# A change to a kernel

A Trainium2 kernel in raw Bass. Each change is traced through the code before it is run; then its result is given, and at the end why.

## The inputs

From the reference program:

~~~python
D_MODEL = 1024
BATCH = 1
SEQ = 512
DEPTH = 2
PLE_DIM = 256
N_EVEN = (DEPTH + 1) // 2
N_ODD = DEPTH // 2
RG_WIDTH = 512
RG_BLOCKS = 8
RG_BLOCK = RG_WIDTH // RG_BLOCKS
RG_CONV = 4
RG_C = 8.0
ML_HEADS = 4
ML_HEAD_DIM = 128
ML_WIDTH = ML_HEADS * ML_HEAD_DIM
ML_CONV = 4
ML_CHUNK = 64
HY_IN = 2 * RG_WIDTH + 4 * ML_WIDTH + 2 * ML_HEADS
HY_MIX = RG_WIDTH + ML_WIDTH
AT_HEADS = 16
AT_KV_HEADS = 4
AT_HEAD_DIM = 64
WINDOW = 128
ROPE_THETA = 10000.0
AT_QKV = (AT_HEADS + 2 * AT_KV_HEADS) * AT_HEAD_DIM
FF_DIM = 3 * D_MODEL
FF_CONV = 3
EPS = 1e-6
N_MIXERS = 4
MACARON_W = 0.5
D_FF = 2816
ROPE_BASE = 10000.0
REL_BUCKETS = 32
REL_MAX_DIST = 128
MLA_HEADS = 16
MLA_Q_RANK = 384
MLA_KV_RANK = 256
MLA_NOPE = 64
MLA_ROPE = 32
MLA_V = 64
MLA_Q_BLOCK = 128
RWKV_HEAD = 64
RWKV_HEADS = D_MODEL // RWKV_HEAD
RWKV_DECAY_LORA = 64
RWKV_A_LORA = 64
RWKV_GATE_LORA = 160
RWKV_GN_EPS = 64e-5
MOBA_HEADS = 16
MOBA_HEAD_DIM = D_MODEL // MOBA_HEADS
MOBA_BLOCK = 256
def setup_inputs(seed=0):
    out = dict(first_inputs(seed))
    for name, value in second_inputs(seed + 1).items():
        if name != "x":
            out[name + "_2"] = value
    return out
def setup_inputs(seed=0):
    import zlib
    import numpy as np
    out = dict(_drawn_inputs(seed))
    spreads = {}
    factors = {'norm_ple': 4.528,
     'rg_b_a': 8.0,
     'rg_b_x': 8.0,
     'ml_conv_b': 6.232,
     'at_q_norm': 8.0,
     'at_k_norm': 8.0,
     'at_sinks': 4.555,
     'ff_conv_b': 3.777,
     'mla_q_norm_2': 8.0,
     'mla_kv_norm_2': 4.984,
     'rwkv_wd1_2': 5.166,
     'rwkv_wd2_2': 4.75,
     'rwkv_a0_2': 4.839,
     'rwkv_gn_w_2': 12.382,
     'rwkv_gn_b_2': 29.003,
     'rwkv_k_k_2': 2.773,
     'rwkv_r_k_2': 3.326}
    for name, (base, spread) in spreads.items():
        noise = np.random.default_rng([zlib.crc32(name.encode()), seed]).standard_normal(out[name].shape)
        drawn = base * np.exp(spread * noise) if base else spread * noise
        out[name] = jnp.asarray(drawn.astype(out[name].dtype))
    for name, factor in factors.items():
        out[name] = (out[name] * factor).astype(out[name].dtype)
    return out
~~~

## The kernel

This version passes the check below. Parts that the changes do not touch are left out, as marked.

~~~python
from contextlib import ExitStack
import numpy as np
import concourse.bass as bass
from concourse import mybir
F32 = mybir.dt.float32
I32 = mybir.dt.int32
ALU = mybir.AluOpType
ACT = mybir.ActivationFunctionType
AX = mybir.AxisListType.X
P = 128
T = 512
NB = T // P
DB = 1024 // P
# ... lines 14 to 20 left out
LORA_G = 160
DECAY = float(np.exp(-0.5))
# ... lines 23 to 62 left out
stage("rw", 0, 36 * 16, 0)
# ... lines 64 to 74 left out
AT = starts()
# ... lines 76 to 89 left out
CONSTS = {"ident": 128, "ones": 128, "halves": 128, "turn": 128, "turn_mla": 128, "upto": 128,
          "before_t": 128, "before": 128, "level": 7 * 128, "level0_t": 128, "sel": 512,
# ... lines 92 to 96 left out
def constants():
# ... lines 98 to 113 left out
    c["level"] = np.concatenate([((i[:, None] >> n) % 2 == 1) * ((i[None, :] >> n) == (i[:, None] >> n) - 1)
                                 for n in range(7)], axis=1) * 1.0
    c["level0_t"] = c["level"][:, :P].T
# ... lines 117 to 127 left out
def build(nc, io):
    with ExitStack() as ctx:
        def sb(name, *shape):
            return ctx.enter_context(nc.sbuf_tensor(name, [P, *shape], F32))
        names = {}
        def S(name):
            if name not in names:
                names[name] = ctx.enter_context(nc.semaphore(name))
            return names[name]
        X = sb("residual", DB, T)
        H = sb("normed", DB, T)
        A = sb("area_a", 24, T)
        B = sb("area_b", 24, T)
        ring = sb("weight_ring", RING, TILE * P)
        TM = sb("temporary", 4, T)
        SQ = sb("squares", 2, T)
        RB = sb("rstd", T)
        PT = sb("per_layer_input", 2, T)
        RW = sb("rwkv_matrices", 5, T)
        V = sb("vector_columns", NV, 1)
        C = sb("constant_matrices", NC)
        MODS = sb("modulations", 144, 1)
# ... lines 150 to 155 stand in the diff
        def const(name, j=0, n=P):
            return C[:, CAT[name] + j * n:CAT[name] + (j + 1) * n]
        product_full, small_full = S("product_full"), S("small_full")
        product_done = [S(f"product_done{b}") for b in range(4)]
        small_done = [S(f"small_done{b}") for b in range(4)]
        def pbank(m):
            return bank[m % 4]
        def sbank(s):
            return bank[4 + s % 4]
        def full(eng, m, more=0):
# ... lines 166 to 168 left out
        def sfull(eng, s):
            eng.wait_ge(small_full, s + 1)
        def sdone(eng, s):
            eng.wait_ge(small_done[s % 4], s // 4 + 1)
# ... lines 173 to 185 left out
        for u in range(32 + LAG + 1):
            for what, v in (("scores", u), ("turned", u - LAG), ("output", u - LAG - 1)):
                if 0 <= v < 32:
                    AT_ORDER[what, v] = len(AT_ORDER)
        def at_small(what, v):
            return AT["at"][1] + AT_ORDER[what, v]
        def at_in_small(what, b):
            s = AT["at_in"][1]
            return s + ((2 * b - 1 if b else 0) if what == "sum" else 2 * b + 2 - (b == 11))
        MLA_ORDER = {}
        MLAG = 3
        for u in range(16 * NB + MLAG):
            if u < 16 * NB:
                MLA_ORDER["scores", u] = len(MLA_ORDER)
            if u >= MLAG:
                MLA_ORDER["turned", u - MLAG] = len(MLA_ORDER)
                if (u - MLAG) % NB == NB - 1:
                    MLA_ORDER["output", (u - MLAG) // NB] = len(MLA_ORDER)
# ... lines 204 to 210 stand in the diff
        LOW = SC[:, 0:512]
        U = SC[:, 512:768].rearrange("p (b v) -> p b v", v=64)
        GROW = SC[:, 768:1026].rearrange("p (b t) -> p b t", t=129)
# ... lines 214 to 231 stand in the diff
            tiles = io["weights"]
            for n in range(6):
                if n >= RING:
                    sp.wait_ge(tile_used, n - RING + 1)
                sp.dma_start(ring[:, n % RING, :], tiles[n]).then_inc(landed[n % RING], 16)
            with sp.Fori(1, TILES // 6) as i:
                for n in range(6):
                    sp.wait_ge(tile_used, i * 6 + (n - RING + 1))
                    sp.dma_start(ring[:, n % RING, :], tiles[i * 6 + n]).then_inc(landed[n % RING], 16)
            for n in range(TILES // 6 * 6, TILES):
# ... lines 242 to 247 left out
        def _(po):
# ... lines 249 to 252 left out
            po.dma_start(RW[:, 0, :], io["v_bias"]).then_inc(S("v_bias_landed"), 16)
            po.dma_start(PT[:, :, :], io["p"][0]).then_inc(S("p0_landed"), 16)
            for h in range(4):
                for j in range(NB):
                    po.wait_ge(S("ml_exp"), 4 * h + j + 1)
                    w = B[:, 12 + 4 * (h % 2) + j, j * P:(j + 1) * P]
                    po.tensor_tensor(w, w, const("upto"), ALU.mult).then_inc(S("ml_masked"), 1)
# ... lines 260 to 267 left out
            po.tensor_copy(B[64:96, 0:16, :], B[64:96, 21:22, :].to_broadcast([32, 16, T]))\
                .then_inc(S("mla_keys_spread"), 1)
        @block.tensor
        def _(pe):
            at = {"m": 0, "s": 0, "w": 0, "free_inc": False, "turn": 0}
            def mm(out, lhsT, rhs, start, stop, inc=None):
                i = pe.matmul(out, lhsT, rhs, start=start, stop=stop)
                if inc is not None:
                    i.then_inc(inc, 1)
                elif at["free_inc"]:
                    i.then_inc(tile_used, 1)
                    at["free_inc"] = False
# ... lines 280 to 293 left out
            def small():
                s = at["s"]
                at["s"] += 1
                if s >= 4:
                    pe.wait_ge(small_done[s % 4], s // 4)
                return s
# ... lines 300 to 309 left out
            def norm_sum(n):
                begin(f"norm{n}")
                s = small()
                for k in range(DB):
                    pe.wait_ge(S("square_ready"), DB * n + k + 1)
                    mm(sbank(s)[:, :], const("ones"), SQ[:, k % 2, :], k == 0, k == DB - 1,
                       small_full if k == DB - 1 else S("square_used"))
            def project(rhs, kb, ready, cols=P, rows=P, rounds=0):
                m = product(rounds)
                for k in range(kb):
                    ready(k)
                    mm(pbank(m)[0:cols, :], weight()[0:rows, 0:cols], rhs(k)[0:rows, :], k == 0, k == kb - 1,
# ... lines 322 to 409 left out
            i.then_inc(small_full, 1)
# ... lines 411 to 461 left out
            for u in range(32 + LAG + 1):
                if u < 32:
                    n, g, half = u // 8, u // 2 % 4, u % 2
                    rows = slice(64 * half, 64 * half + 64)
# ... lines 466 to 470 left out
                if 0 <= u - LAG < 32:
# ... lines 472 to 478 left out
                    i.then_inc(small_full, 1)
# ... lines 480 to 507 left out
            for j0, n in ((0, 3), (3, 2)):
                s = small()
                for j in range(n):
                    pe.wait_ge(S("mla_square"), j0 + j + 1)
                    mm(sbank(s)[:, :], const("ones"), SQ[:, (j0 + j) % 2, :], j == 0, j == n - 1,
                       small_full if j == n - 1 else S("mla_square_used"))
            s = small()
            done(pe, AT["mla_in"][0] + 5)
            mm(sbank(s)[:, :], const("turn_mla"), B[:, 21, :], True, True, small_full)
            begin("mla_q")
            for j in range(17):
# ... lines 519 to 521 left out
                if j >= 1:
                    s = small()
                    done(pe, AT["mla_q"][0] + j - 1)
                    mm(sbank(s)[0:96, :], const("turn_mla")[0:96, 0:96], A[0:96, j - 1, :], True, True, small_full)
            begin("mla_k")
            pe.wait_ge(S("mla_normed"), 5)
            for j in range(8):
                w = weight(2)
                for e in range(2):
                    m = product()
                    for k in range(2):
                        mm(pbank(m)[0:64, :], w[:, k * P + 64 * e:k * P + 64 * e + 64], B[:, 19 + k, :], k == 0, k == 1,
                           product_full if k == 1 else None)
            begin("mla_v")
            for half in range(2):
                token_major(lambda k: B[:, 19 + k, :], 2, T, settled)
# ... lines 538 to 544 left out
            for u in range(16 * NB + MLAG):
                if u < 16 * NB:
                    hd, n = u // NB, u % NB
                    s = small()
                    mm(sbank(s)[:, 0:(n + 1) * P], A[0:96, hd, n * P:(n + 1) * P], B[0:96, hd, 0:(n + 1) * P], True, True,
                       small_full)
                if u >= MLAG:
                    v = u - MLAG
                    hd, n = v // NB, v % NB
                    s = small()
                    pe.wait_ge(S("mla_probs"), v + 1)
                    for b in range(n + 1):
                        i = pe.transpose(sbank(s)[:, b * P:(b + 1) * P], TM[:, v % 4, b * P:(b + 1) * P], const("ident"))
                    i.then_inc(small_full, 1)
                    if n == NB - 1:
                        o = small()
                        for j in range(NB):
                            sdone(pe, mla_small("turned", v - 3 + j))
                        rows = slice(64 * (hd % 2), 64 * (hd % 2) + 64)
                        for b in range(NB):
                            mm(sbank(o)[rows, b * P:], A[:, 16 + 2 * b + hd // 8, hd % 8 * 64:hd % 8 * 64 + 64],
                               B[:, 16 + 4 * (hd % 2) + b, b * P:], b == 0, b == NB - 1,
                               small_full if b == NB - 1 else None)
            begin("mla_out")
            sdone(pe, mla_small("output", 14))
            sdone(pe, mla_small("output", 15))
# ... lines 571 to 586 left out
            for n in range(2):
                done(pe, m0 + n)
                for j in range(8):
                    project(lambda k: TM[:, n, :], 1, settled, rows=64)
            begin("rw_prep")
            for j in range(DB):
                s = small()
                pe.wait_ge(S("kk_square"), j + 1)
                mm(sbank(s)[:, :], const("halves"), SQ[:, j % 2, :], True, True, small_full)
                s = small()
# ... lines 597 to 611 stand in the diff
                        x = A[:, 16 + 2 * g + b, c * P:(c + 1) * P] if j else scaled[:, 4 + b, :]
                        t = pe.transpose(sbank(s)[:, b * P:(b + 1) * P], x, const("ident"))
                    t.then_inc(small_full, 1)
                def z(half):
                    s = small()
                    pe.wait_ge(S("rw_start"), i + 1)
                    sdone(pe, rw_small(i, "turned", 1))
                    sdone(pe, rw_small(i, "matrix", 4 + half))
                    rows = slice(64 * half, 64 * half + 64)
                    for b in range(2):
                        o = sbank(s)[:, 64 * b:64 * b + 64]
                        mm(o, scaled[rows, b, :], START[rows, b, :], True, False)
# ... lines 624 to 631 stand in the diff
                    if lv:
                        sdone(pe, rw_small(i, "inv", lv - 1))
                    for e in range(4):
                        q = slice(e * P, (e + 1) * P)
                        mm(sbank(s)[:, q], RW[:, 1, q], INV[:, q], True, True, small_full if e == 3 else None)
                    for what, j in FILL[lv]:
                        fill[what](j)
                    sdone(pe, s)
                    if lv:
                        sdone(pe, rw_small(i, "invt", lv - 1))
                    if lv < 5:
                        x = small()
                        for e in range(4):
                            q = slice(e * P, (e + 1) * P)
                            mm(sbank(x)[:, q], INVT[:, q], LOW[:, q], True, True, small_full if e == 3 else None)
                    x = small()
# ... lines 648 to 653 stand in the diff
                    sdone(pe, rw_small(i, "z", half))
# ... lines 655 to 661 stand in the diff
                    s = small()
                    rows = slice(64 * half, 64 * half + 64)
                    for b in range(2):
# ... lines 665 to 673 stand in the diff
                    rows = slice(64 * half, 64 * half + 64)
                    for b in range(2):
                        o = sbank(s)[rows, 64 * b:64 * b + 64]
                        mm(o, tok[:, b, rows], U[:, 2 * half + b, :], True, False)
                        mm(o, tok[:, 2 + b, rows], tok[:, 4 + b, rows], False, True, small_full if b else None)
            begin("rw_g")
            for half in range(2):
                for i in range(12, 16):
                    sdone(pe, rw_small(i, "y", half))
            for j in range(DB):
                s = small()
                mm(sbank(s)[:, :], const("halves"), A[:, j, :], True, True, small_full)
                m = product()
                for k in range(2):
                    rows = P if k == 0 else LORA_G - P
                    mm(pbank(m)[:, :], weight()[0:rows, :], PT[0:rows, k, :], k == 0, k == 1, product_full if k else None)
                s = small()
                pe.wait_ge(S("gn_square"), j + 1)
                mm(sbank(s)[:, :], const("halves"), SQ[:, j % 2, :], True, True, small_full)
# ... lines 693 to 702 left out
        def _(act):
            count = {"n": 0}
            def a(out, in_, func, **kw):
                return act.activation(out, in_, func, **kw)
            def own(i):
                count["n"] += 1
                i.then_inc(S("scalar_step"), 1)
                act.wait_ge(S("scalar_step"), count["n"])
            def took(i, m):
                i.then_inc(product_done[m % 4], 1)
            def stook(i, s):
                i.then_inc(small_done[s % 4], 1)
            def norm(n):
# ... lines 716 to 722 left out
                sfull(act, s)
                stook(a(RB[:, :], sbank(s)[:, :], ACT.Sqrt, scale=1 / 1024, bias=vec("eps", 0)), s)
            def up_conv(n, layer):
# ... lines 726 to 728 left out
                with act.Fori(0, 4) as i:
                    for j in range(6):
# ... lines 731 to 733 left out
                        a(TM[:, j % 2, :], pbank(m)[:, :], ACT.Identity, scale=w(i * 6 + j),
# ... lines 735 to 747 left out
            a(SM[:, 80:88], V[:, VAT["c"]:VAT["c"] + 8, 0], ACT.Silu).then_inc(S("c_act"), 1)
            norm(0)
            lam = V[:, VAT["rg_lambda"]:VAT["rg_lambda"] + 4, 0]
            own(a(SM[:, 0:4], lam, ACT.Abs))
            own(a(SM[:, 4:8], SM[:, 0:4], ACT.Exp, scale=-1.0))
            act.wait_ge(S("lambda_one_plus"), 1)
            a(SM[:, 12:16], SM[:, 8:12], ACT.Ln).then_inc(S("lambda_log"), 1)
# ... lines 755 to 786 left out
            a(B[:, 0:4, :], B[:, 8:12, :], ACT.Exp, scale=-1.0).then_inc(S("rg_a"), 1)
            a(B[:, 16:20, :], B[:, 8:12, :], ACT.Tanh).then_inc(S("rg_tanh"), 1)
            act.wait_ge(S("rg_ratio"), 1)
            a(B[:, 16:20, :], B[:, 16:20, :], ACT.Sqrt, scale=2.0).then_inc(S("rg_root"), 1)
# ... lines 791 to 799 left out
            for hd in range(4):
                for j in range(NB):
                    w = B[:, 12 + 4 * (hd % 2) + j, j * P:]
                    act.wait_ge(S("ml_exponent"), 4 * hd + j + 1)
                    a(w, w, ACT.Exp).then_inc(S("ml_exp"), 1)
# ... lines 805 to 833 left out
            for u in range(32 + LAG):
                if u < 32:
                    act.wait_ge(S("at_minus_max"), u + 1)
                    n, g, half = u // 8, u // 2 % 4, u % 2
                    for e in range(2):
                        o = 2 * (u % 4) + e
                        p = TM[:, u % 4, 256 * e + (0 if n else 128):256 * e + 256]
                        a(p, p, ACT.Exp, bias=SM[:, o:o + 1], accum_out=SM[:, 8 + o:9 + o]).then_inc(S("at_exp"), 1)
                        a(SM[:, 16 + o:17 + o], vec("at_sinks", 4 * g + 2 * e + half), ACT.Exp,
                          bias=SM[:, o:o + 1]).then_inc(S("at_exp"), 1)
                if 0 <= u - LAG + 1 < 32:
                    v = u - LAG + 1
                    s = at_small("turned", v)
                    sfull(act, s)
                    for e in range(2):
                        cols = slice(256 * e + (0 if v >= 8 else 128), 256 * e + 256)
                        i = a(B[:, 12 + v % 4, cols], sbank(s)[:, cols], ACT.Identity)
                    stook(i, s)
                if u >= LAG:
# ... lines 853 to 855 left out
                    sfull(act, s)
                    rows = slice(64 * half, 64 * half + 64)
                    stook(a(B[rows, 4 + 2 * g:6 + 2 * g, n * P:(n + 1) * P],
                            sbank(s)[rows, 0:256].rearrange("p (e t) -> p e t", e=2), ACT.Identity), s)
# ... lines 860 to 881 left out
            for j in range(5):
                if j in (2, 3):
                    act.wait_ge(S("mla_square_used"), j - 1)
                if j == 4:
                    sfull(act, s0)
                done(act, m0 + j)
                a(SQ[:, j % 2, :], B[:, 16 + j, :], ACT.Square).then_inc(S("mla_square"), 1)
            for j, width in ((0, 384), (1, 256)):
                sfull(act, s0 + j)
                stook(a(TM[:, j, :], sbank(s0 + j)[:, :], ACT.Sqrt, scale=1 / width, bias=vec("eps", 0)), s0 + j)
# ... lines 892 to 899 left out
            for u in range(16 * NB + MLAG - 1):
                if u < 16 * NB:
# ... lines 902 to 904 left out
                    a(p, p, ACT.Exp, bias=SM[:, o:o + 1], accum_out=SM[:, 4 + o:5 + o]).then_inc(S("mla_exp"), 1)
# ... lines 906 to 910 left out
                sfull(act, s)
                if v >= 8 and n == 0:
                    sfull(act, mla_small("output", hd - 2))
                stook(a(B[:, 16 + 4 * (hd % 2):17 + 4 * (hd % 2) + n, n * P:(n + 1) * P],
                        sbank(s)[:, 0:(n + 1) * P].rearrange("p (b t) -> p b t", t=P), ACT.Identity), s)
                if n == NB - 1:
                    s = mla_small("output", hd)
                    rows = slice(64 * (hd % 2), 64 * (hd % 2) + 64)
                    sfull(act, s)
                    stook(a(H[rows, hd // 2, :], sbank(s)[rows, :], ACT.Identity), s)
# ... lines 921 to 929 left out
            for j, (out, rows, func) in enumerate(((TM[0:64, 0, :], 64, ACT.Tanh), (TM[0:64, 1, :], 64, ACT.Identity),
# ... lines 931 to 933 left out
                took(a(out, pbank(m)[0:rows, :], func), m)
            for n, (first, name) in enumerate(((16, "rwkv_w0"), (8, "rwkv_a0"))):
                for j in range(DB):
                    m = m0 + 28 + 8 * n + j
                    full(act, m)
                    took(a(B[:, first + j, :], pbank(m)[:, :], ACT.Sigmoid, bias=vec(name, j)), m)
            s0 = AT["rw_prep"][1]
            for j in range(DB):
                act.wait_ge(S("kk_raw"), j + 1)
                if j >= 2:
                    sfull(act, s0 + 2 * (j - 2))
# ... lines 945 to 958 stand in the diff
                s = rw_small(i, "turned", 0)
                sfull(act, s)
                stook(a(TM[:, 2, :], sbank(s)[:, :], ACT.Identity), s)
                for half in range(2):
                    s = rw_small(i, "z", half)
                    sfull(act, s)
                    stook(a(Z[:, 2 * half:2 * half + 2, :], sbank(s)[:, 0:P].rearrange("p (b v) -> p b v", v=64),
                            ACT.Identity), s)
                for half in range(2):
                    s = rw_small(i, "y", half)
                    rows = slice(64 * half, 64 * half + 64)
                    sfull(act, s)
                    stook(a(A[rows, 2 * g:2 * g + 2, c * P:(c + 1) * P],
                            sbank(s)[rows, 0:256].rearrange("p (b t) -> p b t", t=P), ACT.Identity), s)
            s0 = AT["rw_g"][1]
            for j in range(DB):
                act.wait_ge(S("gn_centred"), j + 1)
                a(SQ[:, j % 2, :], TM[:, j % 2, :], ACT.Square).then_inc(S("gn_square"), 1)
                sfull(act, s0 + 2 * j + 1)
                stook(a(TM[:, 2 + j % 2, :], sbank(s0 + 2 * j + 1)[:, :], ACT.Sqrt, scale=1 / 64, bias=vec("gn_eps", 0)),
# ... lines 979 to 983 left out
        def _(dve):
# ... lines 985 to 987 left out
            ts, tt, stt = dve.tensor_scalar, dve.tensor_tensor, dve.scalar_tensor_tensor
            def own(i):
                count["n"] += 1
                i.then_inc(S("vector_step"), 1)
                dve.wait_ge(S("vector_step"), count["n"])
            def took(i, m):
                i.then_inc(product_done[m % 4], 1)
            def stook(i, s):
                i.then_inc(small_done[s % 4], 1)
            def norm(n, gain, shift=None, out=None):
                sdone(dve, AT[f"norm{n}"][1])
                own(dve.reciprocal(RB[:, :], RB[:, :]))
                for k in range(DB):
                    i = stt(H[:, k, :], X[:, k, :], gain(k), RB[:, :], ALU.mult, ALU.mult)
                    if shift is not None:
                        own(i)
                        i = ts(H[:, k, :], H[:, k, :], shift(k), None, ALU.add)
                    i.then_inc(out or S("normed_ready"), 1)
            def up_conv(n, layer):
# ... lines 1007 to 1009 left out
                with dve.Fori(0, 4) as i:
                    for j in range(6):
# ... lines 1012 to 1014 left out
                        stt(t[:, 1:], pbank(m)[:, 0:T - 1], w(1, i * 6 + j), t[:, 1:], ALU.mult, ALU.add)\
                            .then_inc(S("vector_step"), 1)
                        dve.wait_ge(S("vector_step"), i * 6 + (base + j + 1))
                        took(stt(t[:, 2:], pbank(m)[:, 0:T - 2], w(0, i * 6 + j), t[:, 2:], ALU.mult, ALU.add), m)
# ... lines 1019 to 1028 left out
            def add(name):
                m0 = AT[name][0]
                step = 2 if name.startswith("down") else 1
                for k in range(DB):
                    m = m0 + step * k
                    full(dve, m)
                    took(tt(X[:, k, :], X[:, k, :], pbank(m)[:, :], ALU.add), m)
                    if step == 2:
# ... lines 1037 to 1049 left out
            e, u, lg = SM[:, 4:8], SM[:, 8:12], SM[:, 12:16]
            ts(u, e, 1.0, None, ALU.add).then_inc(S("lambda_one_plus"), 1)
            dve.wait_ge(S("lambda_one_plus"), 1)
            own(ts(SM[:, 16:20], u, -1.0, None, ALU.add))
            own(ts(SM[:, 20:24], SM[:, 16:20], 0.0, None, ALU.is_equal))
            own(tt(SM[:, 16:20], SM[:, 16:20], SM[:, 20:24], ALU.add))
            own(dve.reciprocal(SM[:, 16:20], SM[:, 16:20]))
# ... lines 1057 to 1065 left out
            for j in range(12):
# ... lines 1067 to 1074 left out
                stt(out[:, 3:], raw[:, 0:T - 3], w(0), out[:, 3:], ALU.mult, ALU.add).then_inc(S("conv_done"), 1)
# ... lines 1076 to 1081 left out
            for j in range(4):
                sdone(dve, s0 + 2 * j)
                ts(B[:, 8 + j, :], B[:, 8 + j, :], SM[:, 12 + j:13 + j], None, ALU.mult).then_inc(S("log_a"), 1)
# ... lines 1085 to 1093 left out
            ts(ones, f, -1.0, None, ALU.mult).then_inc(S("gate_rows"), 1)
# ... lines 1095 to 1099 left out
            ts(B[:, 16:20, :], B[:, 16:20, :], 1e-33, None, ALU.max).then_inc(S("rg_ratio"), 1)
# ... lines 1101 to 1112 left out
            dve.tensor_copy(SM[:, 32:48], sbank(s0)[:, 0:16]).then_inc(small_done[s0 % 4], 1)
# ... lines 1114 to 1158 left out
            ts(B[:, 1, :], B[:, 0, :], 0.5, None, ALU.mult).then_inc(S("angles"), 1)
# ... lines 1160 to 1250 left out
            for j0, n, name in ((0, 3, "mla_q_norm"), (3, 2, "mla_kv_norm")):
                t = TM[:, j0 // 3, :]
                sdone(dve, s0 + j0 // 3)
                own(dve.reciprocal(t, t))
                for j in range(n):
                    b = B[:, 16 + j0 + j, :]
                    stt(b, b, vec(name, j), t, ALU.mult, ALU.mult).then_inc(S("mla_normed"), 1)
# ... lines 1258 to 1260 left out
            sfull(dve, s0 + 2)
            stook(tt(TM[64:96, 2, :], sbank(s0 + 2)[64:96, :], sin, ALU.mult), s0 + 2)
            own(tt(kr, kr, cos, ALU.mult))
            sdone(dve, s0 + 2)
            tt(kr, kr, TM[64:96, 2, :], ALU.add).then_inc(S("mla_key"), 1)
            s0 = AT["mla_q"][1]
            for j in range(16):
                q, t = A[64:96, j, :], TM[64:96, 2 + j % 2, :]
                sfull(dve, s0 + j)
                if j == 0:
                    dve.wait_ge(S("mla_key"), 1)
                stook(tt(t, sbank(s0 + j)[64:96, :], sin, ALU.mult), s0 + j)
                own(tt(q, q, cos, ALU.mult))
                sdone(dve, s0 + j)
# ... lines 1275 to 1281 left out
            scale = float(96 ** -0.5)
            for u in range(16 * NB + 1):
                if u < 16 * NB:
                    n, o = u % NB, u % 4
                    s, w = mla_small("scores", u), TM[:, o, 0:(n + 1) * P]
                    sfull(dve, s)
                    if u >= 4:
                        sfull(dve, mla_small("turned", u - 4))
                    stook(stt(w, sbank(s)[:, 0:(n + 1) * P], scale, C[:, CAT["causal"] + 512 - (n + 1) * P:CAT["causal"] + 512],
                              ALU.mult, ALU.add), s)
                    sdone(dve, s)
                    own(dve.tensor_reduce(SM[:, o:o + 1], w, AX, ALU.max))
                    ts(SM[:, o:o + 1], SM[:, o:o + 1], -1.0, None, ALU.mult).then_inc(S("mla_minus_max"), 1)
                if u >= 1:
# ... lines 1296 to 1299 left out
                    own(dve.reciprocal(SM[:, 8 + o:9 + o], SM[:, 4 + o:5 + o]))
                    ts(w, w, SM[:, 8 + o:9 + o], None, ALU.mult).then_inc(S("mla_probs"), 1)
# ... lines 1302 to 1311 left out
            own(ts(SM[:, 0:48], mu, -1.0, 1.0, ALU.mult, ALU.add))
            last = (7, 15, 23, 24, 25, 27)
            dve.wait_ge(S("normed_ready"), DB * 11)
            for n in range(6):
                if n >= 2:
                    full(dve, m0 + last[n - 2])
                for k in range(DB):
                    b = B[:, 8 * (n % 2) + k, :]
                    own(ts(b, H[:, k, :], SM[:, 8 * n + k:8 * n + k + 1], None, ALU.mult))
                    stt(b[:, 1:], H[:, k, 0:T - 1], vec("rwkv_mu", 8 * n + k), b[:, 1:], ALU.mult, ALU.add)\
                        .then_inc(S("mixed"), 1)
            s0 = AT["rw_prep"][1]
            for j in range(DB):
                done(dve, m0 + 28 + j)
                for c in range(NB):
                    d = B[:, 16 + j, c * P:(c + 1) * P]
                    i = dve.tensor_tensor_scan(d, const("ones"), d, 0.0, ALU.mult, ALU.add)
                i.then_inc(S("rw_summed"), 1)
            full(dve, m0 + 43)
            for j in range(DB):
                done(dve, m0 + 8 + j)
                ts(B[:, j, :], A[:, 8 + j, :], vec("rwkv_k_k", j), None, ALU.mult).then_inc(S("kk_raw"), 1)
                s = s0 + 2 * j
                sfull(dve, s)
                stook(ts(TM[:, j % 2, :], sbank(s)[:, :], 1e-24, None, ALU.max), s)
                done(dve, m0 + 36 + j)
                own(ts(TM[:, 2, :], B[:, 8 + j, :], -1.0, vec("rwkv_k_a", j), ALU.add, ALU.mult))
                own(stt(A[:, 8 + j, :], TM[:, 2, :], 1.0, A[:, 8 + j, :], ALU.add, ALU.mult))
                stt(TM[:, 3, :], A[:, j, :], vec("rwkv_r_k", j), A[:, 8 + j, :], ALU.mult, ALU.mult)\
                    .then_inc(S("bonus_product"), 1)
                dve.wait_ge(S("kk_root"), j + 1)
                own(dve.reciprocal(TM[:, j % 2, :], TM[:, j % 2, :]))
                own(tt(B[:, j, :], B[:, j, :], TM[:, j % 2, :], ALU.mult))
                own(tt(B[:, 8 + j, :], B[:, 8 + j, :], B[:, j, :], ALU.mult))
                s += 1
# ... lines 1347 to 1392 stand in the diff
                        if lv:
                            sdone(dve, rw_small(i, what, lv - 1))
# ... lines 1395 to 1413 stand in the diff
                s = s0 + 2 * j
                sfull(dve, s)
                stook(stt(y, sbank(s)[:, :], -1 / 64, A[:, j, :], ALU.mult, ALU.add), s)
                sdone(dve, s)
                dve.memset(SM[:, 61:62], 0.0).then_inc(S("gn_centred"), 1)
                sdone(dve, s + 1)
                r = TM[:, 2 + j % 2, :]
                own(dve.reciprocal(r, r))
                own(stt(y, y, vec("rwkv_gn_w", j), r, ALU.mult, ALU.mult))
                own(stt(y, y, vec("rwkv_gn_b", j), H[:, j, :], ALU.add, ALU.add))
# ... lines 1424 to 1430 left out
def _padded(w, rows, cols):
    out = np.zeros((rows, cols), w.dtype)
# ... lines 1433 to 1447 left out
        own = np.concatenate([_gate_up(i["ff_w_up"][l], 3072), _blocks(i["ff_w_down"][l])]).reshape(24, 24, P, P)
# ... lines 1449 to 1481 left out
def _vectors(i):
    def cols(a):
        return np.asarray(a, np.float32).reshape(-1, P).T
# ... lines 1485 to 1501 left out
    half = np.float32(10000.0) ** (-np.arange(32, dtype=np.float32) * np.float32(2.0 / 64))
# ... lines 1503 to 1508 left out
def _mla_tables():
    inv = np.float32(10000.0) ** (-np.arange(0, 32, 2, dtype=np.float32) / np.float32(32))
    ang = (np.arange(T, dtype=np.float32)[None, :] * inv[:, None]).astype(np.float64)
# ... lines 1512 to 1545 left out
~~~

## The check

Each version is built for the chip and then run in the instruction-level simulator with its race detector on. The run must end, and the outputs must be finite and agree with the reference within bounds. A version can fail by a data race, a semaphore race, a deadlock, NaN or inf, wrong values, a read of memory that it has not written, or a refusal by the build. The simulator fills memory that was never written with NaN and refuses most reads of bytes that still belong to an earlier tile. The race detector takes semaphore waits and drains, with what follows from them, as order. Queue order serves between TensorE's matmuls and transposes, except in the row-tile case below; on another engine it does not order a compute instruction's write after an earlier compute instruction's read, whatever the distance. It also counts as data races, when nothing orders them, two engines on one PSUM bank and 32-partition quadrant, reads included; two matmuls from different row tiles of one tiling mode into one bank and quadrant; and two Pool instructions in which different Q7 cores both read or both write the same 16 partitions, the cores being counted from each operand's start partition. A wait on an engine's compute instruction covers its earlier compute instructions. Most reads of SBUF or PSUM bytes last written under another tensor's name are refused, padding included.

## Change 1, to the kernel above

~~~diff
--- before.py
+++ after.py
@@ -150,6 +150,7 @@
         GS = sb("modulated_gains", 48, 1)
         SM = sb("small_columns", 96)
         SC = sb("rwkv_scratch", 1536)
+        SA = sb("rwkv_scaled", 2, T)
         bank = [ctx.enter_context(nc.psum_tensor(f"bank{b}", [P, T], F32)) for b in range(8)]
         def vec(name, j):
             return V[:, VAT[name] + j, :]
@@ -204,7 +205,7 @@
         def mla_small(what, u):
             return AT["mla"][1] + MLA_ORDER[what, u]
         STEPS = [(c, g) for c in range(NB) for g in range(4)]
-        scaled = TM[:, 0:2, :].rearrange("p a (b t) -> p (a b) t", t=P)
+        scaled_of = [x.rearrange("p a (b t) -> p (a b) t", t=P) for x in (TM[:, 0:2, :], SA[:, :, :])]
         tok = TM[:, 2:4, :].rearrange("p a (b t) -> p (a b) t", t=P)
         Z = tok[:, 6:8, :].rearrange("p a (b v) -> p (a b) v", v=64)
         INV, INVT = SQ[:, 0, :], SQ[:, 1, :]
@@ -214,18 +215,30 @@
         SHRINK = SC[:, 1026:1282].rearrange("p (b t) -> p b t", t=P)
         START = SC[:, 1282:1410].rearrange("p (b v) -> p b v", v=64)
         STATE = RB[:, :].rearrange("p (b v) -> p b v", v=64)
-        DV, DN, DS = SM[:, 48:50], SM[:, 50:52], SM[:, 52:54]
-        RW_ORDER = [("matrix", j) for j in range(4)]
+        DV, DN = SM[:, 48:50], SM[:, 50:52]
+        DS = [SM[:, 52:54], SM[:, 54:56]]
+        def decay_end(c, g):
+            return SM[:, 62 + 8 * (c % 2) + 2 * g:64 + 8 * (c % 2) + 2 * g]
+        RW_ORDER = []
         FILL = {0: [("matrix", 4), ("turned", 1)], 1: [("matrix", 5), ("turned", 0)], 2: [("matrix", 6), ("z", 0)],
                 3: [("matrix", 7), ("z", 1)], 4: [("matrix", 8)], 5: [("matrix", 9)]}
         for lv in range(6):
             RW_ORDER += [("low", lv), *FILL[lv], *([("inv", lv)] if lv < 5 else []), ("invt", lv)]
-        RW_ORDER += [("u", 0), ("y", 0), ("y", 1), ("state", 0), ("state", 1)]
-        RW_AT = {what: n for n, what in enumerate(RW_ORDER)}
+        RW_TAIL = [("u", 0), ("y", 0), ("y", 1), ("state", 0), ("state", 1)]
+        RW_AT = {}
+        for j in range(4):
+            RW_AT[0, "matrix", j] = len(RW_AT)
+        for i in range(len(STEPS)):
+            for what, j in RW_ORDER:
+                RW_AT[i, what, j] = len(RW_AT)
+            for j in range(4 if i + 1 < len(STEPS) else 0):
+                RW_AT[i + 1, "matrix", j] = len(RW_AT)
+            for what, j in RW_TAIL:
+                RW_AT[i, what, j] = len(RW_AT)
         MATRICES = ((0, 4), (4, 0), (6, 0), (4, 2), (6, 2))
         MASKS = ("before", "before_t", "before_t", "upto", "upto")
         def rw_small(step, what, j=0):
-            return AT["rw"][1] + len(RW_ORDER) * step + RW_AT[what, j]
+            return AT["rw"][1] + RW_AT[step, what, j]
         block = ctx.enter_context(nc.Block())
         @block.sync
         def _(sp):
@@ -597,15 +610,21 @@
                 pe.wait_ge(S("bonus_product"), j + 1)
                 mm(sbank(s)[:, :], const("halves"), TM[:, 3, :], True, True, small_full)
             begin("rw")
+            def product_matrix(step, j):
+                left, right = MATRICES[j // 2]
+                s = small()
+                rows = slice(64 * (j % 2), 64 * (j % 2) + 64)
+                x = scaled_of[step % 2]
+                for b in range(2):
+                    mm(sbank(s)[:, b * P:(b + 1) * P], x[rows, left + b, :], x[rows, right + b, :],
+                       True, True, small_full if b else None)
+            pe.wait_ge(S("rw_scaled"), 2)
+            for j in range(4):
+                product_matrix(0, j)
             for i, (c, g) in enumerate(STEPS):
-                pe.wait_ge(S("rw_scaled"), 2 * (i + 1))
+                scaled = scaled_of[i % 2]
                 def matrix(j):
-                    left, right = MATRICES[j // 2]
-                    s = small()
-                    rows = slice(64 * (j % 2), 64 * (j % 2) + 64)
-                    for b in range(2):
-                        mm(sbank(s)[:, b * P:(b + 1) * P], scaled[rows, left + b, :], scaled[rows, right + b, :],
-                           True, True, small_full if b else None)
+                    product_matrix(i, j)
                 def turned(j):
                     s = small()
                     for b in range(2 if j else 4):
@@ -624,8 +643,6 @@
                         mm(o, RW[:, 2, (2 * half + b) * P:(2 * half + b + 1) * P], tok[:, 4 + b, 64 * half:64 * half + 64],
                            False, True, small_full if b else None)
                 fill = {"matrix": matrix, "turned": turned, "z": z}
-                for j in range(4):
-                    matrix(j)
                 pe.wait_ge(S("inverse_started"), 2 * (i + 1))
                 for lv in range(6):
                     s = small()
@@ -648,6 +665,10 @@
                     for e in range(4):
                         q = slice(e * P, (e + 1) * P)
                         mm(sbank(x)[:, q], LOW[:, q], INVT[:, q], True, True, small_full if e == 3 else None)
+                if i + 1 < len(STEPS):
+                    pe.wait_ge(S("rw_scaled"), 2 * (i + 2))
+                    for j in range(4):
+                        product_matrix(i + 1, j)
                 s = small()
                 sdone(pe, rw_small(i, "invt", 5))
                 for half in range(2):
@@ -655,7 +676,7 @@
                 for e in range(4):
                     mm(sbank(s)[:, 64 * e:64 * e + 64], INVT[:, e * P:(e + 1) * P], Z[:, e, :], True, True,
                        small_full if e == 3 else None)
-                sdone(pe, s)
+                u = s
                 for j in range(6, 10):
                     sdone(pe, rw_small(i, "matrix", j))
                 for half in range(2):
@@ -665,9 +686,9 @@
                         e = 2 * half + b
                         o = sbank(s)[rows, b * P:(b + 1) * P]
                         mm(o, START[rows, b, :], scaled[rows, 2 + b, :], True, False)
-                        mm(o, U[:, e, :], RW[:, 3, e * P:(e + 1) * P], False, False)
-                        mm(o, tok[:, 4 + b, 64 * half:64 * half + 64], RW[:, 4, e * P:(e + 1) * P], False, True,
-                           small_full if b else None)
+                        mm(o, tok[:, 4 + b, 64 * half:64 * half + 64], RW[:, 4, e * P:(e + 1) * P], False, False)
+                        sdone(pe, u)
+                        mm(o, U[:, e, :], RW[:, 3, e * P:(e + 1) * P], False, True, small_full if b else None)
                 sdone(pe, rw_small(i, "turned", 0))
                 for half in range(2):
                     s = small()
@@ -945,14 +966,19 @@
                 a(SQ[:, j % 2, :], B[:, j, :], ACT.Square).then_inc(S("kk_square"), 1)
                 sdone(act, s0 + 2 * j)
                 a(TM[:, j % 2, :], TM[:, j % 2, :], ACT.Sqrt).then_inc(S("kk_root"), 1)
-            for i, (c, g) in enumerate(STEPS):
+            def decays(i):
+                c, g = STEPS[i]
                 act.wait_ge(S("rw_middle"), i + 1)
                 for b in range(2):
                     d = B[:, 16 + 2 * g + b, c * P:(c + 1) * P]
                     a(GROW[:, b, 0:1], DV[:, b:b + 1], ACT.Exp)
                     a(GROW[:, b, 1:129], d, ACT.Exp, scale=-DECAY, bias=DV[:, b:b + 1])
                     a(SHRINK[:, b, :], d, ACT.Exp, scale=DECAY, bias=DN[:, b:b + 1])
-                a(DS, DN, ACT.Exp).then_inc(S("rw_decays"), 1)
+                a(DS[i % 2], DN, ACT.Exp).then_inc(S("rw_decays"), 1)
+            decays(0)
+            for i, (c, g) in enumerate(STEPS):
+                if i + 1 < len(STEPS):
+                    decays(i + 1)
                 s = rw_small(i, "turned", 1)
                 sfull(act, s)
                 stook(a(TM[:, 3, 0:256], sbank(s)[:, 0:256], ACT.Identity), s)
@@ -1347,46 +1373,70 @@
                 sfull(dve, s)
                 stook(tt(H[:, j, :], sbank(s)[:, :], A[:, 16 + j, :], ALU.mult), s)
             own(dve.memset(STATE, 0.0))
-            for i, (c, g) in enumerate(STEPS):
+            def heads(x):
+                return x.rearrange("p (e t) -> p e t", t=P)
+            def each(m):
+                return m.unsqueeze(1).to_broadcast([P, 4, P])
+            def middle(i):
+                c, g = STEPS[i]
+                d = B[:, 16 + 2 * g:18 + 2 * g, c * P + 63:c * P + 64]
+                ts(DV, d[:, :, 0], DECAY, None, ALU.mult)
+                ts(DN, d[:, :, 0], -DECAY, None, ALU.mult).then_inc(S("rw_middle"), 1)
+            def scale(i, part):
+                c, g = STEPS[i]
                 cs = slice(c * P, (c + 1) * P)
-                middle = B[:, 16 + 2 * g:18 + 2 * g, c * P + 63:c * P + 64]
-                dve.wait_ge(S("rw_summed"), DB)
-                ts(DV, middle[:, :, 0], DECAY, None, ALU.mult)
-                ts(DN, middle[:, :, 0], -DECAY, None, ALU.mult).then_inc(S("rw_middle"), 1)
-                dve.wait_ge(S("rw_decays"), i + 1)
-                for b in range(2):
-                    own(ts(START[:, b, :], STATE[:, 2 * g + b, :], DS[:, b:b + 1], None, ALU.mult))
-                dve.memset(SM[:, 60:61], 0.0).then_inc(S("rw_start"), 1)
-                stt(scaled[:, 0:2, :], B[:, 2 * g:2 * g + 2, cs], -1.0, GROW[:, :, 0:P], ALU.mult, ALU.mult)
-                tt(scaled[:, 2:4, :], A[:, 2 * g:2 * g + 2, cs], GROW[:, :, 1:129], ALU.mult)
-                tt(scaled[:, 4:6, :], B[:, 8 + 2 * g:10 + 2 * g, cs], SHRINK[:, :, :], ALU.mult).then_inc(S("rw_scaled"), 1)
-                tt(scaled[:, 6:8, :], A[:, 8 + 2 * g:10 + 2 * g, cs], SHRINK[:, :, :], ALU.mult).then_inc(S("rw_scaled"), 1)
-                def matrix(j):
-                    s = rw_small(i, "matrix", j)
-                    o = 256 * (j % 2)
-                    sfull(dve, s)
-                    stook(tt(RW[:, j // 2, o:o + 256].rearrange("p (b t) -> p b t", t=P),
-                             sbank(s)[:, 0:256].rearrange("p (b t) -> p b t", t=P),
-                             const(MASKS[j // 2]).unsqueeze(1).to_broadcast([P, 2, P]), ALU.mult), s)
-                def heads(x):
-                    return x.rearrange("p (e t) -> p e t", t=P)
-                def each(m):
-                    return m.unsqueeze(1).to_broadcast([P, 4, P])
-                for j in range(4):
-                    matrix(j)
+                x = scaled_of[i % 2]
+                if part == 0:
+                    dve.wait_ge(S("rw_decays"), i + 1)
+                    stt(x[:, 0:2, :], B[:, 2 * g:2 * g + 2, cs], -1.0, GROW[:, :, 0:P], ALU.mult, ALU.mult)
+                elif part == 1:
+                    tt(x[:, 2:4, :], A[:, 2 * g:2 * g + 2, cs], GROW[:, :, 1:129], ALU.mult)
+                    dve.tensor_copy(decay_end(c, g), GROW[:, :, 128])
+                else:
+                    source = B if part == 2 else A
+                    tt(x[:, 2 * part:2 * part + 2, :], source[:, 8 + 2 * g:10 + 2 * g, cs], SHRINK[:, :, :], ALU.mult)\
+                        .then_inc(S("rw_scaled"), 1)
+            def matrix(i, j):
+                s = rw_small(i, "matrix", j)
+                o = 256 * (j % 2)
+                sfull(dve, s)
+                stook(tt(RW[:, j // 2, o:o + 256].rearrange("p (b t) -> p b t", t=P),
+                         sbank(s)[:, 0:256].rearrange("p (b t) -> p b t", t=P),
+                         const(MASKS[j // 2]).unsqueeze(1).to_broadcast([P, 2, P]), ALU.mult), s)
+            def start_inverse(i):
                 for j in range(4):
                     sdone(dve, rw_small(i, "matrix", j))
-                own(tt(heads(INV), heads(RW[:, 0, :]), each(const("level", 0)), ALU.mult))
+                tt(heads(INV), heads(RW[:, 0, :]), each(const("level", 0)), ALU.mult)
+                own(tt(heads(INVT), heads(RW[:, 1, :]), each(const("level0_t")), ALU.mult))
                 tt(heads(INV), heads(INV), each(const("ident")), ALU.add).then_inc(S("inverse_started"), 1)
-                own(tt(heads(INVT), heads(RW[:, 1, :]), each(const("level0_t")), ALU.mult))
                 tt(heads(INVT), heads(INVT), each(const("ident")), ALU.add).then_inc(S("inverse_started"), 1)
+            dve.wait_ge(S("rw_summed"), DB)
+            own(dve.memset(SM[:, 70:78], 1.0))
+            middle(0)
+            for part in range(4):
+                scale(0, part)
+            for j in range(4):
+                matrix(0, j)
+            start_inverse(0)
+            middle(1)
+            for i, (c, g) in enumerate(STEPS):
                 for lv in range(6):
                     s = rw_small(i, "low", lv)
                     sfull(dve, s)
                     if lv:
                         sfull(dve, rw_small(i, "invt", lv - 1))
                     stook(tt(heads(LOW), heads(sbank(s)[:, :]), each(const("level", lv + 1)), ALU.mult), s)
-                    matrix(4 + lv)
+                    matrix(i, 4 + lv)
+                    if lv == 0:
+                        for half in range(2 if i >= 4 else 0):
+                            sdone(dve, rw_small(i - 4, "state", half))
+                        dve.wait_ge(S("rw_scaled"), 2 * (i + 1))
+                        for b in range(2):
+                            st = ts(START[:, b, :], STATE[:, 2 * g + b, :], decay_end(c - 1, g)[:, b:b + 1],
+                                    DS[i % 2][:, b:b + 1], ALU.mult, ALU.mult)
+                        st.then_inc(S("rw_start"), 1)
+                    elif lv <= 4 and i + 1 < len(STEPS):
+                        scale(i + 1, lv - 1)
                     for what, x in (("inv", INV), ("invt", INVT))[lv == 5:]:
                         s = rw_small(i, what, lv)
                         sfull(dve, s)
@@ -1395,19 +1445,23 @@
                         elif what == "inv":
                             dve.wait_ge(S("inverse_started"), 2 * (i + 1))
                         stook(tt(x, x, sbank(s)[:, :], ALU.add), s)
+                if i + 1 < len(STEPS):
+                    for j in range(4):
+                        matrix(i + 1, j)
                 s = rw_small(i, "u")
                 sfull(dve, s)
                 stook(dve.tensor_copy(SC[:, 512:768], sbank(s)[:, 0:256]), s)
+                if i + 1 < len(STEPS):
+                    start_inverse(i + 1)
+                if i + 2 < len(STEPS):
+                    middle(i + 2)
+                dve.wait_ge(S("rw_start"), i + 1)
                 for half in range(2):
                     s = rw_small(i, "state", half)
                     rows = slice(64 * half, 64 * half + 64)
                     sfull(dve, s)
                     stook(tt(STATE[rows, 2 * g:2 * g + 2, :], START[rows, :, :],
                              sbank(s)[rows, 0:P].rearrange("p (b v) -> p b v", v=64), ALU.add), s)
-                for half in range(2):
-                    sdone(dve, rw_small(i, "state", half))
-                for b in range(2):
-                    own(ts(STATE[:, 2 * g + b, :], STATE[:, 2 * g + b, :], GROW[:, b, 128:129], None, ALU.mult))
             m0, s0 = AT["rw_g"][:2]
             for j in range(DB):
                 y = TM[:, j % 2, :]
~~~

### Trace

1. The hunks, in order.
 - New SBUF tensor `SA` [P, 2, T].
 - `scaled` becomes `scaled_of` = (`TM[:, 0:2]`, `SA`).
 - `DS` becomes two column pairs, SM 52:54 and 54:56. `decay_end(c, g)` takes SM 62..77. `RW_AT` becomes a per-step table in which matrices 0..3 of step i+1 stand before `u` of step i.
 - PE: `product_matrix(step, j)`; four matrices before the loop, then four of the next step after `invt` 5.
 - PE: `sdone(pe, s)` for u moves into the y groups, whose two later matmuls swap.
 - ACT: `decays(i)` runs one step ahead.
 - DVE: `middle`, `scale`, `matrix` and `start_inverse` are split out and pipelined. The `START` write moves to lv 0, the `STATE` decay is folded into it, and the end-of-step `sdone` on state is removed. `rw_start` is now raised by the second `ts` on START.

2. Space. `SA` adds 2*512*4 = 4096 bytes per partition. RING, TILE, NC and NV are in left-out lines, so the total cannot be formed.

3. Small numbering. Within a step, matrices 4..9 are 6, turned 2, z 2, low 6, inv 5, invt 6, which is 27. Four early matrices and five tail entries make 36, so 36*16 = 576 and agrees with `stage("rw", 0, 36 * 16, 0)`. PE issues M0..M3 for step 0, then per step RW_ORDER, M0..M3 of the next, u, y0, y1, st0, st1. The table lists the same order. It closes.

4. Can the bank rotation deadlock? With u at number k, M0..M3 are k-4..k-1. `small()` for u waits for M0 to be done. DVE runs `matrix(i + 1, j)` for j 0..3 before `sfull` of u, so M0 is drained. y0, y1 and st0 wait on M1, M2 and M3; st1 waits on u. No cycle.

5. Is `decays(i + 1)` at the top of ACT's step i reachable? It waits `rw_middle` >= i+2. For i=0 that is `middle(1)`, issued before DVE's loop. For i=7 it is `middle(8)`, issued in DVE's step 6 after u. ACT finishes y of step 6 first, and y needs only u and the matrices. At i=15 nothing is asked. It closes.

6. GROW, SHRINK, DV, DN. `middle(i+2)` follows `start_inverse(i+1)` and all of `scale(i+1, *)`, so ACT's wait on `rw_middle` covers DVE's reads of GROW. DV and DN are rewritten after DVE waited `rw_decays` >= i+2 in `scale(i+1, 0)`, which covers ACT's reads. DS[i%2] is rewritten by `decays(i+2)` after `middle(i+2)`, which is later than START's read at step i. It closes.

7. `decay_end`. For c=0, (c-1)%2 = 1 gives columns 70..77, and `own(dve.memset(SM[:, 70:78], 1.0))` fills exactly those. For c=1 the read is 62+2g, copied in `scale(i-4, 1)`; the wait `rw_scaled` >= 2*(i+1) covers that copy. At c=3 it reads 62+2g, copied at c=2. Is the arithmetic the same? Before, STATE was multiplied by GROW[128] and the next START by DS; now both factors are applied together. It agrees.

8. Double buffer for scaled. Step i's lv 1..4 write `scaled_of[(i+1)%2]`. The last reader is PE's y of step i-1. DVE passed `sfull` on state of step i-1, which comes later on PE. It closes.

9. RW, INV, INVT, LOW, U. M0..M3 of step i+1 overwrite RW 0 and 1; PE's last read of RW 1 is low 5, below the awaited number, and DVE's own reads were covered by `own` and the `inverse_started` wait. `start_inverse(i+1)` writes INVT after `sfull` of u, whose matmuls read it. Inside it, `own` on the INVT product also covers the earlier INV product. U is rewritten after state of the preceding step is full. It closes.

10. The y groups: START opens, tok*RW4 continues, `sdone(pe, u)`, and U*RW3 stops. Each b group ends before the next start flag in that bank, so the clearing described in the Trainium skill's page "PSUM — Partial Sum Buffer" does not cut an open group. It closes.

11. START, SC 1282:1410. DVE reads it at the end of step 0: `stook(tt(STATE[rows, 2 * g:2 * g + 2, :], START[rows, :, :], ...` for both halves. DVE writes it again in step 1, lv 0: `st = ts(START[:, b, :], STATE[...], decay_end(...), DS..., ALU.mult, ALU.mult)`. What orders the write after these reads? DVE queue order does not count in this check. The removed block held `sdone(dve, rw_small(i, "state", half))`, which did it.
 The waits left between them in step 1:
 - `sfull(dve, low 0)`. With u of step 0 at k, the states are k+3 and k+4, low 0 is k+5. Its `small()` waits for k+1, y0, drained by ACT.
 - `sfull` of matrix 4, k+6. Its `small()` waits for k+2, y1, also ACT's.
 - `if i >= 4` is false at i=1.
 - `rw_scaled` >= 4, raised in step 0's lv 3 and lv 4, before the state adds.
 PE's `inverse_started` >= 4 is also raised by DVE before the state adds. The first instruction that needs st0 drained is turned 1, k+7, and st1 is needed by inv 0, k+8. DVE waits on inv 0 only after the START write.

12. Does any other wait reach st0 or st1? ACT's y drains depend on PE's y, which precedes state on PE. For i=5, the added `sdone` waits name states of step 1, not 4. Hence no wait covers the reads. The `dve.wait_ge(S("rw_start"), i + 1)` guards the opposite pair, START's read of STATE before the state add rewrites STATE, and that one is sound.

13. STATE itself: group g is written at step i-4 and read at step i after `sdone` on both halves. DVE's last STATE write at step 15 precedes the next use of RB by the norm chain, whose lines are partly left out.

14. Weighing. Numbering, double buffers, decay algebra and ACT's lookahead all hold. The START rewrite at step 1 is unordered with step 0's state adds on DVE, on every schedule, since no semaphore connects them. The forecast is a data race on START's SBUF bytes; an overrun of space cannot be computed from the printed lines.

Verdict before the run: it fails with a data race (chance of passing: 7 in 100).

### Result

The version failed with a data race.

~~~text
RaceCondition: Single-core race (core 0)
WRITE(rwkv_scratch) without proper synchronization with prior op READ(rwkv_scratch) which is DVE instruction #1650, but this WRITE is only synchronized with DVE instructions through #1647.
Prior Instruction I-15638 : DVE TensorTensor wait:S[small_full]>=394 out=[dt.float32@rstd_set:[[512, 64], [1, 128]]] in=[dt.float32@rwkv_scratch_set+1282:[[1536, 64], [1, 128]], dt.float32@bank5_set:[[512, 64], [1, 128]]] op=AluOpType.add  update:S[small_done1]++1
Current Instruction I-15646 : DVE TensorScalarPtr wait:S[rw_scaled]>=4 out=[dt.float32@rwkv_scratch_set+1282:[[1536, 128], [1, 64]]] in=[dt.float32@rstd_set+128:[[512, 128], [1, 64]], dt.float32@small_columns_set+72:[[96, 128], [1, 1]], dt.float32@small_columns_set+54:[[96, 128], [1, 1]]] op0=AluOpType.mult reverse0=False op1=AluOpType.mult reverse1=False apply_transpose=False is_tensor_scalar_addr=False is_scalar_tensor_tensor=False is_tensor_tensor_scan=False negate_second_output=False 
~~~

## Trying a fix

Steps 11 and 12 found it: #1650 is step 0's first state add reading `START` at 1282 (`bank5`, `small_done1`), and the write is step 1's `START`, synchronized only through #1647. Waiting for both preceding state adds at lv 0 mends every step and subsumes the `i - 4` wait.

~~~diff
--- before.py
+++ after.py
@@ -1429,6 +1429,6 @@
                     matrix(i, 4 + lv)
                     if lv == 0:
-                        for half in range(2 if i >= 4 else 0):
-                            sdone(dve, rw_small(i - 4, "state", half))
+                        for half in range(2 if i else 0):
+                            sdone(dve, rw_small(i - 1, "state", half))
                         dve.wait_ge(S("rw_scaled"), 2 * (i + 1))
                         for b in range(2):
~~~

Both state adds of step i-1 precede the wait on DVE and need nothing later, so no deadlock arises. The wait covers their `START` reads and the older `STATE` write. No count or space changes; the next increment on each awaited bank follows PE's own wait for the same count. The remaining risk is a hidden race in the pipelined buffers or in left-out uses of SM 62..77; the traced pairs close, so passing is likely. Chance of passing: 88 in 100.

The patched version passed the check.

The pass confirms that a wait on the preceding step's two state adds supplies the missing order, and the check found no second fault behind the first; the patched version was not run on a chip. It cures the fault. It places the wait in the next step, after low 0 and matrix 4, rather than at the end of the step, and leaves the rest of the pipelining as the change made it.

## Why change 1 failed

The deciding rule is the check's: queue order on VectorE does not order a write after an earlier read, so a wait or an explicit drain must cover the read. Before the change the end-of-step `sdone(dve, rw_small(i, "state", half))` did that for both halves.

On a chip harm is unlikely. VectorE is strict FIFO, and low 0 and matrix 4 run between the last START read and the write (not run).

The trace in hindsight. The forecast was right. Step 11 decided it, with the correct pair and the reason the remaining waits stop short of the state adds; step 12 rightly ruled out the other waits. Recounted: 27 + 4 + 5 = 36 small products a step. Step 2 left the space total open, since RING, TILE, NC and NV are left out; the failing version reached the simulator, so 4096 more bytes fitted. The patched version passing with all else unchanged also settles the doubts on numbering, deadlock and decay values for the simulator. Step 13's remark on RB partly rests on left-out lines.

To carry over. When a change removes a completion wait, list every earlier read of each buffer that is written again after it, reads by the writing engine included, and find what orders the write after each read. Look at the first trips, where an `i >= 4` guard is still empty, and at the later ones, where the guarded wait may name too old a step. In this check, among compute instructions, queue order alone serves only between TensorE's matmuls and transposes, except between matmuls from different row tiles of one tiling mode into one bank and quadrant.
